# A change to a kernel

A Trainium2 kernel in raw Bass. Each change is traced through the code before it is run; then its result is given, and at the end why.

## The inputs

From the reference program:

~~~python
D_MODEL = 1024
BATCH = 1
SEQ = 128
DEPTH = 1
DEC_BATCH = 1
DEC_SEQ = 128
PAST_LEN = 128
GRID_W = 64
N_HEADS_ATT = 8
N_KV_HEADS = 2
GQA_GROUP = N_HEADS_ATT // N_KV_HEADS
DH_ATT = 64
D_ATT = N_HEADS_ATT * DH_ATT
ROPE_THETA = 10000.0
Q_BLOCK = 128
N_HEADS_M = 4
DH_M = 128
D_M = N_HEADS_M * DH_M
CHUNK = 128
D_MIX = D_ATT + D_M
N_GATE_COLS = 4 * N_HEADS_M
P_IN = D_ATT + 2 * N_KV_HEADS * DH_ATT + 4 * D_M + N_GATE_COLS
N_EXPERTS = 64
TOP_K = 8
N_GROUPS = 8
TOPK_GROUPS = 4
D_EXPERT = 256
ROUTED_SCALE = 2.5
TOKEN_BLOCK = 128
EPS = 1e-6
NEG_INIT = -1e30
kernel_name = "hybrid_mlstm_gqa_moe_diffusion_step"
_drawn_inputs = setup_inputs
def setup_inputs(seed: int = 0) -> dict:
    key = jax.random.key(seed)
    ks = jax.random.split(key, 32)
    nrm = lambda i, shape, s=1.0: jax.random.normal(ks[i], shape, jnp.float32) * s
    d = D_MODEL
    return {
        "x_prompt": nrm(0, (BATCH, SEQ, d)),
        "x_sample": nrm(1, (DEC_BATCH, DEC_SEQ, d)),
        "cache_attn_k": nrm(2, (DEC_BATCH, DEPTH, N_KV_HEADS, PAST_LEN, DH_ATT)),
        "cache_attn_v": nrm(3, (DEC_BATCH, DEPTH, N_KV_HEADS, PAST_LEN, DH_ATT)),
        "state_mlstm_c": nrm(4, (DEC_BATCH, DEPTH, 2, N_HEADS_M, DH_M, DH_M), 0.1),
        "state_mlstm_n": nrm(5, (DEC_BATCH, DEPTH, 2, N_HEADS_M, DH_M), 0.1),
        "state_mlstm_m": nrm(6, (DEC_BATCH, DEPTH, 2, N_HEADS_M), 0.5),
        "c": nrm(7, (DEC_BATCH, d)),
        "c_ctx": nrm(8, (d,)),
        "w_mod": nrm(9, (DEPTH, d, 6 * d), 0.3 * d ** -0.5),
        "b_mod": nrm(10, (DEPTH, 6 * d), 0.02),
        "norm1_w": 1.0 + nrm(11, (DEPTH, d), 0.05),
        "norm2_w": 1.0 + nrm(12, (DEPTH, d), 0.05),
        "w_in": nrm(13, (DEPTH, d, P_IN), d ** -0.5),
        "q_norm_w": 1.0 + nrm(14, (DEPTH, DH_ATT), 0.05),
        "k_norm_w": 1.0 + nrm(15, (DEPTH, DH_ATT), 0.05),
        "b_gates": nrm(16, (DEPTH, 2, 2, N_HEADS_M), 0.1) + jnp.array([0.0, 3.0], jnp.float32)[None, :, None, None],
        "m_norm_w": 1.0 + nrm(17, (DEPTH, D_M), 0.05),
        "w_out": nrm(18, (DEPTH, D_MIX, d), D_MIX ** -0.5),
        "router_w": nrm(19, (DEPTH, d, N_EXPERTS), d ** -0.5),
        "router_bias": nrm(20, (DEPTH, N_EXPERTS), 0.01),
        "w_gate": nrm(21, (DEPTH, N_EXPERTS, d, D_EXPERT), d ** -0.5),
        "w_up": nrm(22, (DEPTH, N_EXPERTS, d, D_EXPERT), d ** -0.5),
        "w_down": nrm(23, (DEPTH, N_EXPERTS, D_EXPERT, d), D_EXPERT ** -0.5),
        "ws_gate": nrm(24, (DEPTH, d, D_EXPERT), d ** -0.5),
        "ws_up": nrm(25, (DEPTH, d, D_EXPERT), d ** -0.5),
        "ws_down": nrm(26, (DEPTH, D_EXPERT, d), D_EXPERT ** -0.5),
    }
def setup_inputs(seed=0):
    import zlib
    import numpy as np
    out = dict(_drawn_inputs(seed))
    spreads = {}
    factors = {'cache_attn_k': 4.052,
     'cache_attn_v': 4.055,
     'state_mlstm_c': 5.06,
     'state_mlstm_n': 8.0,
     'state_mlstm_m': 7.33,
     'q_norm_w': 8.0,
     'm_norm_w': 8.0,
     'router_bias': 2.764}
    for name, (base, spread) in spreads.items():
        noise = np.random.default_rng([zlib.crc32(name.encode()), seed]).standard_normal(out[name].shape)
        drawn = base * np.exp(spread * noise) if base else spread * noise
        out[name] = __import__('jax').numpy.asarray(drawn.astype(out[name].dtype))
    for name, factor in factors.items():
        out[name] = (out[name] * factor).astype(out[name].dtype)
    return out
~~~

## The kernel

This version passes the check below. Parts that the changes do not touch are left out, as marked.

~~~python
from contextlib import ExitStack
import numpy as np
import concourse.bass as bass
from concourse import mybir
F32 = mybir.dt.float32
F32R = mybir.dt.float32r
I32 = mybir.dt.int32
ALU = mybir.AluOpType
ACT = mybir.ActivationFunctionType
AX = mybir.AxisListType
P = 128
NST = 2
D = 1024
KD = D // P
NH, NKV, DH = 8, 2, 64
GQ = NH // NKV
NM, DM = 4, 128
NE, TOPK, NG, TOPG = 64, 8, 8, 4
GE = NE // NG
FE = 256
JF = FE // P
# ... lines 22 to 24 left out
ROUTED_SCALE = 2.5
# ... lines 26 to 28 left out
CHUNKS = [(0, 512), (512, 272), (784, 512), (1296, 512), (1808, 512), (2320, 512)]
HEADS = [[0, 2, 4, 6, 1, 3, 5, 7], [0, 2, 1, 3, 4, 6, 5, 7]]
ROWS = 40
CAP = 64
ROUNDS = NST * P // CAP
EW = KD * FE
SLOT = 3 * EW
# ... lines 36 to 41 stand in the diff
    with ctx:
        early = ExitStack()
        late = ExitStack()
        def sb(name, shape, dt=F32, where=ctx):
            return where.enter_context(nc.sbuf_tensor(name, shape, dt))
        def sem(name):
            return ctx.enter_context(nc.semaphore(name))
        def bc(ap, axis, shape):
            return ap.unsqueeze(axis).to_broadcast(shape)
        bank = [ctx.enter_context(nc.psum_tensor(f"bank{b}", [P, 512], F32)) for b in range(8)]
        filled = [sem(f"bank{b}_filled") for b in range(8)]
# ... lines 53 to 59 stand in the diff
                     "pj5_0:4 pj5_1:5 bm0_0:6 bm0_1:7 pv0:0 pt1_0:1 pt1_1:2 pt1_2:3 pt1_3:4 rg2_0:5 rg2_1:6 "
# ... lines 61 to 67 stand in the diff
        for name, b, reads in plan:
            before[name] = n_drain[b]
# ... lines 70 to 72 left out
        def claim(name):
            if before[name]:
                nc.tensor.wait_ge(drained[where[name]], before[name])
            return bank[where[name]]
        def complete(name, ins):
            ins.then_inc(filled[where[name]], 1)
        def product(eng, name):
            eng.wait_ge(filled[where[name]], fills[name])
            return bank[where[name]]
        def drain(name, ins):
            ins.then_inc(drained[where[name]], 1)
        def evacuated(eng, name):
            eng.wait_ge(drained[where[name]], drains[name])
        ring = sb("ring", [P, NSLOT * SLOT])
        xt = sb("xt", [P, NST, D])
# ... lines 88 to 95 left out
        ccol = sb("ccol", [P, NST, KD])
# ... lines 97 to 101 left out
        modc = sb("modc", [P, 2, KD, NST])
# ... lines 103 to 128 left out
        m0 = sb("m0", [ROWS, 1], where=early)
# ... lines 130 to 148 left out
        ws = sb("ws", [P, SLOT], where=late)
        before_tok = sb("before_tok", [P, P], where=late)
        iota = sb("iota", [P, CAP], where=late)
        hhi = sb("hhi", [P, NST, KD, P], F32R, where=late)
        hlo = sb("hlo", [P, NST, KD, P], F32R, where=late)
        pone = sb("pone", [P, NST, 2, CAP], F32R, where=late)
# ... lines 155 to 160 left out
        yhi = sb("yhi", [P, 2, 512], F32R, where=late)
        ylo = sb("ylo", [P, 2, 512], F32R, where=late)
        sc = sb("sc", [P, NST, NE], where=late)
# ... lines 164 to 169 left out
        gmask = sb("gmask", [P, NST, 2, NG], where=late)
        bm = sb("bm", [P, NST, NE], where=late)
        brep = sb("brep", [P, NST, NE], where=late)
# ... lines 173 to 180 stand in the diff
        sact = xn[:, 512:1024].rearrange("p (j n) -> p j n", j=JF)
        outb = xn[:, :].rearrange("p (s d) -> p s d", s=NST)
        late.close()
        x_loaded, c_loaded, col_loaded = sem("x_loaded"), sem("c_loaded"), sem("col_loaded")
        chunk_loaded = [sem(f"chunk_loaded{i}") for i in range(4)]
# ... lines 186 to 192 stand in the diff
        sq_ready, ms_ready, sd_ready, xn_ready = sem("sq_ready"), sem("ms_ready"), sem("sd_ready"), sem("xn_ready")
        ab_ready, ab2_ready = sem("ab_ready"), sem("ab2_ready")
        qk_ms, qk_sd = sem("qk_ms"), sem("qk_sd")
        qk_ready = sem("qk_ready")
        kout_ready = sem("kout_ready")
        gates_in, lf_abs, lf_exp, lf_ln, rows_in, rows_exp, m0_set = (
            sem("gates_in"), sem("lf_abs"), sem("lf_exp"), sem("lf_ln"), sem("rows_in"), sem("rows_exp"), sem("m0_set"))
        mx_ready, p_exp, p_ready = sem("mx_ready"), sem("p_exp"), sem("p_ready")
        dlog_ready, dexp_ready, d_ready = sem("dlog_ready"), sem("dexp_ready"), sem("d_ready")
        kw_ready = sem("kw_ready")
        mw_loaded, state_out = sem("mw_loaded"), sem("state_out")
        h_ms, h_sd, o_sig, hm_ready = sem("h_ms"), sem("h_sd"), sem("o_sig"), sem("hm_ready")
        x1_ready = sem("x1_ready")
        score_ready, chosen_ready, posm_ready, cnt_ready = (
            sem("score_ready"), sem("chosen_ready"), sem("posm_ready"), sem("cnt_ready"))
        hhi_ready, ssil_ready, sact_ready, acc_ready = sem("hhi_ready"), sem("ssil_ready"), sem("sact_ready"), sem("acc_ready")
        dve_done, act_done, pool_done = sem("dve_done"), sem("act_done"), sem("pool_done")
        out_done = sem("out_done")
        gu_loaded = [sem(f"gu_loaded{s}") for s in range(NSLOT)]
        dn_loaded = [sem(f"dn_loaded{s}") for s in range(NSLOT)]
        one_ready, one_used = sem("one_ready"), sem("one_used")
        x_filled = [sem(f"xe_filled{i}") for i in range(2)]
        x_copied = [sem(f"xe_copied{i}") for i in range(2)]
        t_filled, t_copied = sem("t_filled"), sem("t_copied")
# ... lines 217 to 222 stand in the diff
            seen[key] += 1
            ins.then_inc(s, 1)
# ... lines 225 to 232 left out
        mod_first = {}
        proj_chunk = {}
        last_use = []
        used = 0
        for what in ("A0", "A1", 0, 1, 2, 3, "g1", 4, "m0", "m1", 5, "g2"):
# ... lines 238 to 242 left out
            else:
                lo, w = CHUNKS[what]
# ... lines 245 to 267 left out
        def _(sp):
            def chunk_free(i):
                if isinstance(last_use[i], str):
                    product(sp, last_use[i])
                else:
                    sp.wait_ge(chunk_used, last_use[i])
            def load_chunk(i):
                if i >= 4:
                    chunk_free(i - 4)
                for src, off, w in loads[i]:
# ... lines 278 to 285 stand in the diff
                sp.dma_start(ring[:, s * SLOT:s * SLOT + EW], gate_dram[e]).then_inc(gu_loaded[s], 16)
                sp.dma_start(ring[:, s * SLOT + EW:s * SLOT + 2 * EW], up_dram[e]).then_inc(gu_loaded[s], 16)
            def load_down(s, e):
                sp.dma_start(ring[:, s * SLOT + 2 * EW:(s + 1) * SLOT], down_dram[e]).then_inc(dn_loaded[s], 16)
# ... lines 290 to 294 left out
            product(sp, "y1_1")
# ... lines 296 to 307 stand in the diff
                    for s in (2 * pr, 2 * pr + 1):
                        load_gate_up(s, e0 + s)
                    sp.wait_ge(y_filled, done * 2 + (2 * pr + 2))
# ... lines 311 to 314 left out
            sp.wait_ge(cnt_ready, 1)
            cnt = sp.value_load(cint[0:1, 0:1], min_val=0, max_val=NST * P)
            for r in range(1, ROUNDS):
# ... lines 318 to 327 stand in the diff
                then_wait(pool, "pool", pool_done, ins)
            chain(pool.memset(ident[:, :], 0.0))
            pool.affine_select(out=ident[:, :], in_=ident[:, :], compare_op=ALU.not_equal, fill=1.0, base=0,
                               pattern=[[-1, P]], channel_multiplier=1).then_inc(consts, 1)
            pool.memset(ones[:, :], 1.0).then_inc(consts, 1)
# ... lines 333 to 388 left out
            pool.affine_select(out=before_tok[:, :], in_=before_tok[:, :], compare_op=ALU.is_gt, fill=0.0, base=0,
                               pattern=[[1, P]], channel_multiplier=-1).then_inc(late_consts, 1)
            pool.iota(iota[:, :], [[1, CAP]], base=0, channel_multiplier=0,
                      allow_small_or_imprecise_dtypes=True).then_inc(late_consts, 1)
# ... lines 393 to 400 stand in the diff
            def chunk_ready(i):
# ... lines 402 to 417 left out
            def mod_columns(name, buf):
                evacuated(pe, f"r{name}_0")
                evacuated(pe, f"r{name}_1")
                prod = f"c{name}" if name[0] == "A" else f"cM{name[1]}"
                ps = claim(prod)
                for k in range(KD):
                    ins = mm(ps[:, NST * k:NST * k + NST], rsb[0:BROW, buf, k::KD], pick[0:BROW, :, 0],
                             start=True, stop=True)
                complete(prod, ins)
# ... lines 427 to 435 left out
            def transpose_tokens(prefix, ready, count):
                pe.wait_ge(ready, count)
                for b in range(4):
                    ps = claim(f"{prefix}{b}")
                    for k in range(4):
                        ins = nc.tensor.transpose(ps[:, k * P:k * P + P], xnv[:, b % 2, 4 * (b // 2) + k, :], ident[:, :])
                    complete(f"{prefix}{b}", ins)
            def project(c):
                lo, w = CHUNKS[c]
                chunk_ready(proj_chunk[c])
                wv = chunk(proj_chunk[c])[:, 0:KD * w].rearrange("p (k n) -> p k n", k=KD)
# ... lines 447 to 452 stand in the diff
                pe.wait_ge(qk_ready, s + 1)
# ... lines 454 to 554 left out
            def m_out_transposes(s):
                pe.wait_ge(hm_ready, s + 1)
                ps = claim(f"hm{s}")
# ... lines 558 to 573 stand in the diff
            pe.wait_ge(gates_in, 1)
            ps = claim("gatesT")
# ... lines 576 to 621 left out
            for s in range(NST):
# ... lines 623 to 625 left out
                for n in range(2):
                    ps = claim(f"y{s}_{n}")
                    for k in range(KD):
                        ins = mm(ps[:, :], hT[:, k, s * P:s * P + P], wout[:, k, 512 * n:512 * n + 512],
                                 start=(k == 0), stop=(k == KD - 1))
# ... lines 631 to 642 stand in the diff
            for s in range(NST):
                for a in range(2):
                    ps = claim(f"hb{s}_{a}")
# ... lines 646 to 659 stand in the diff
            mm(ps[:, NE:2 * NE], ones[:, :], chosen[:, 0, :], start=True, stop=False)
            mm(ps[:, NE:2 * NE], before_tok[:, :], chosen[:, 1, :], start=False, stop=True)
            mm(ps[:, 2 * NE:3 * NE], ones[:, :], chosen[:, 0, :], start=True, stop=False)
# ... lines 663 to 677 stand in the diff
                    pe.wait_ge(posm_ready, 1)
                ps = bank[7] if half == 0 else bank[4]
                for k in range(4):
                    kk = 4 * half + k
                    for i, (s, h) in enumerate(((0, hhi), (0, hlo), (1, hhi), (1, hlo))):
                        ins = mm(ps[:, k * P:k * P + P], h[:, s, kk, :], pone[:, s, :, :].rearrange("p a b -> p (a b)"), start=(i == 0), stop=(i == 3))
                ins.then_inc(x_filled[half], 1)
            def slots_to_tokens(e, pair_no):
                pe.wait_ge(one_ready, pair_no + 1)
                for s in range(NST):
                    nc.tensor.transpose(bank[5][:, s * P:s * P + P], pone_f(s), ident[:, :])
                for s in range(NST):
                    ins = mm(bank[5][:, 256:258], pone_f(s), gate[:, s, bass.ds(e, 2)], start=(s == 0), stop=(s == 1))
# ... lines 691 to 701 stand in the diff
                        w = ring[:, base:base + 2 * EW].rearrange("p (g k f) -> p g k f", g=2, k=KD)[:, :, k, :]
# ... lines 703 to 764 stand in the diff
            pe.wait_ge(cnt_ready, 1)
# ... lines 766 to 769 left out
            pe.sem_inc(all_done, 1)
# ... lines 771 to 780 stand in the diff
            act.wait_ge(c_loaded, 32)
# ... lines 782 to 788 stand in the diff
                A(rstd[:, i, :], ss[:, i, :], ACT.Sqrt).then_inc(sd_ready, 1)
            def layer_input(prefix, a, b):
                for n in (1, 3):
# ... lines 792 to 796 left out
                    drain(f"{prefix}{n}", ins)
            def copy_out(name, dst, cols_=slice(0, 512), src_shape=None, **kw_):
# ... lines 799 to 802 left out
                drain(name, A(dst, src, ACT.Copy, **kw_))
# ... lines 804 to 812 stand in the diff
            def proj_out(c):
                lo, w = CHUNKS[c]
                copy_out(f"pj{c}_1", proj[:, 1, lo:lo + w], slice(0, w))
            def softmax_exp(s):
                nk = (s + 1) * P
                per = 512 // nk
                for h in range(NH):
# ... lines 820 to 827 left out
                    if h % per == per - 1:
                        drain(name, ins)
# ... lines 830 to 909 left out
            A(sc[:, :, :].rearrange("p s e -> p (s e)"), ps[:, 0:2 * NE], ACT.Sigmoid).then_inc(score_ready, 1)
            act.wait_ge(score_ready, 1)
            act.sem_inc(drained[where["rt"]], 1)
            for s in range(NST):
                for a in range(2):
                    ps = product(act, f"hb{s}_{a}")
                    drain(f"hb{s}_{a}", A(hhi[:, s, 4 * a:4 * a + 4, :], ps[:, :].rearrange("p (a b) -> p a b", a=4), ACT.Copy))
            ps = product(act, "sg")
            drain("sg", A(ssil[:, :, :], ps[:, :].rearrange("p (a b) -> p a b", a=JF), ACT.Silu))
            def gathered(half, n):
# ... lines 920 to 941 stand in the diff
            cnt = act.value_load(cint[0:1, 0:1], min_val=0, max_val=NST * P)
# ... lines 943 to 946 left out
        def _(dve):
            V = nc.vector
            def chain(ins):
                then_wait(dve, "dve", dve_done, ins)
# ... lines 951 to 956 left out
            def token_norm(i):
                dve.wait_ge(sq_ready, 2 * (i + 1))
                V.tensor_scalar(ss[:, i, :], ss[:, i, :], 1.0 / D, EPS, ALU.mult, ALU.add).then_inc(ms_ready, 1)
                dve.wait_ge(sd_ready, i + 1)
                chain(V.reciprocal(rstd[:, i, :], rstd[:, i, :]))
                for s in range(NST):
                    V.tensor_scalar(xnv[:, s, :, :], xt[:, s, :].rearrange("t (p k) -> t k p", k=KD),
                                    rstd[:, i, s:s + 1], None, ALU.mult).then_inc(xn_ready, 1)
            def rows_out(name, buf):
                ps = product(dve, f"r{name}_0")
                drain(f"r{name}_0", V.tensor_copy(rsb[0:BROW, buf, 0:512], ps[0:BROW, :]))
            def mod_vector(name, q, j, mc):
                ps = product(dve, name)
                drain(name, V.tensor_tensor(mc[:, q, :, :], ps[:, 0:KD * NST].rearrange("p (k s) -> p k s", k=KD),
                                            bc(bcol[:, j, :], 2, [P, KD, NST]), ALU.add))
            def mod_scale(name, i, mc, ac, ready):
                evacuated(dve, name)
                V.scalar_tensor_tensor(out=ac[:, :, :], in0=mc[:, 1, :, :], scalar=1.0,
                                       in1=bc(ncol[:, i, :], 2, [P, KD, NST]), op0=ALU.add, op1=ALU.mult).then_inc(ready, 1)
                dve.wait_ge(ready, 1)
            def layer_input(prefix, a, b):
                for n in (0, 2):
                    ps = product(dve, f"{prefix}{n}")
                    for i in range(4):
                        k = 4 * (n // 2) + i
# ... lines 982 to 992 stand in the diff
            layer_input("xT", acol, modc)
            def proj_out(c):
                lo, w = CHUNKS[c]
                ps = product(dve, f"pj{c}_0")
                drain(f"pj{c}_0", V.tensor_copy(proj[:, 0, lo:lo + w], ps[:, 0:w]))
            def qk_norm(s):
# ... lines 999 to 1004 left out
                V.tensor_scalar(ssq[:, :], ssq[:, :], 1.0 / DH, EPS, ALU.mult, ALU.add).then_inc(qk_ms, 1)
# ... lines 1006 to 1063 left out
            def softmax_norm(s):
# ... lines 1065 to 1067 left out
                pv = pw[:, 0:NH * nk].rearrange("p (h k) -> p h k", k=nk)
# ... lines 1069 to 1222 left out
            drain("nT", V.tensor_copy(nst[:, :], ps[0:NH, 0:P]))
            dve.wait_ge(o_sig, 2)
            heads_out(1)
            for s in range(NST):
                for n in range(2):
# ... lines 1228 to 1231 left out
                    drain(f"y{s}_{n}", ins)
                    evacuated(dve, f"y{s}_{n}")
                    V.tensor_tensor(xt[:, s, w], xt[:, s, w], gb[:, s, w], ALU.add).then_inc(x1_ready, 1)
# ... lines 1235 to 1241 stand in the diff
                    ins = V.max(b8[:, s, g, :], bi[:, s, g * GE:(g + 1) * GE])
            chain(ins)
            chain(V.tensor_tensor(gs[:, :, :], b8[:, :, :, 0], b8[:, :, :, 1], ALU.add))
            for s in range(NST):
# ... lines 1246 to 1256 left out
                chain(V.tensor_tensor(grp(bm), grp(bm), bc(gmask[:, s, 1, :], 2, [P, NG, GE]), ALU.add))
                chain(V.max(b8b[:, s, :], bm[:, s, :]))
# ... lines 1259 to 1271 stand in the diff
                    dve.wait_ge(drained[where[f"hb{s}_{a}"]], drains[f"hb{s}_{a}"] - 1)
                    v = slice(4 * a, 4 * a + 4)
                    ins = V.tensor_tensor(hlo[:, s, v, :], ps[:, :].rearrange("p (a b) -> p a b", a=4),
                                          hhi[:, s, v, :].bitcast(F32), ALU.subtract)
# ... lines 1276 to 1335 stand in the diff
                with dve.If(cnt > r * overflow_at):
                    all_pairs(r)
# ... lines 1338 to 1345 stand in the diff
_OUTS = [("y_prompt", (1, P, D)), ("y_sample", (1, P, D)), ("new_attn_k", (1, 1, NKV, P, DH)),
# ... lines 1347 to 1353 left out
    for axis, where in enumerate((tok // GRID_W, tok % GRID_W)):
# ... lines 1355 to 1374 left out
~~~

## The check

Each version is built for the chip and then run in the instruction-level simulator with its race detector on. The run must end, and the outputs must be finite and agree with the reference within bounds. A version can fail by a data race, a semaphore race, a deadlock, NaN or inf, wrong values, a read of memory that it has not written, or a refusal by the build. The simulator fills memory that was never written with NaN and refuses most reads of bytes that still belong to an earlier tile.

## Change 1, to the kernel above

~~~diff
--- before.py
+++ after.py
@@ -36,6 +36,7 @@
 NSLOT = 4
 CT = 4
 BROW = P // CT * (CT - 1) + NST
+SPANS = [(1, 4), (4, 8), (8, NE // 4 - 1)]
 CH = 4096
 def build(nc, t, o, overflow_at=CAP):
     ctx = ExitStack()
@@ -53,7 +54,7 @@
         drained = [sem(f"bank{b}_drained") for b in range(8)]
         def banks(text):
             return [(name, int(b), 1) for name, b in (item.split(":") for item in text.split())]
-        plan = banks("xT0:0 xT1:1 xT2:2 xT3:3 rA0_0:4 rA0_1:5 rA1_0:6 rA1_1:7 cA0:4 cA1:5 "
+        plan = banks("rA0_0:4 rA0_1:5 cA0:6 xT0:0 xT1:1 xT2:2 xT3:3 rA1_0:7 rA1_1:4 cA1:5 "
                      "pj0_0:0 pj0_1:1 pj1_0:2 pj1_1:3 pj2_0:0 pj2_1:1 gatesT:5 pj3_0:2 pj3_1:3 aq0:6 ak0:7 "
                      "rg1_0:4 rg1_1:5 cols:6 s0_0:7 s0_1:4 pj4_0:0 pj4_1:1 aq1:5 ak1:6 qm0:2 km0:3 rm0_0:7 rm0_1:4 "
                      "s1_0:0 s1_1:1 s1_2:2 s1_3:3 cM0:5 rm1_0:6 rm1_1:7 pt0_0:4 pt0_1:5 st0:6 cM1:7 "
@@ -61,7 +62,7 @@
                      "qm1:7 km1:0 pv1:1 nd0_0:2 nd0_1:3 den0:4 st1:5 bm1_0:6 bm1_1:7 c0:0 c1:1 in_0:2 in_1:3 "
                      "gg1_0:4 gg1_1:5 gg1_2:6 gg1_3:7 nT:0 nd1_0:1 nd1_1:2 den1:3 hm0:4 y0_0:5 y0_1:6 hm1:7 "
                      "y1_0:0 y1_1:4 gg2_0:1 gg2_1:2 gg2_2:3 gg2_3:7 x2T0:5 x2T1:6 x2T2:0 x2T3:4 rt:5")
-        plan += [("hb0_0", 6, 2), ("hb0_1", 4, 2), ("hb1_0", 0, 2), ("hb1_1", 1, 2), ("sg", 2, 1), ("su", 3, 1),
+        plan += [("hb0_0", 6, 2), ("hb0_1", 4, 2), ("hb1_0", 0, 2), ("hb1_1", 1, 2), ("sg", 2, 1),
                  ("pos", 7, 1)]
         where, fills, drains, before = {}, {}, {}, {}
         n_fill, n_drain = [0] * 8, [0] * 8
@@ -173,8 +174,8 @@
         b8b = sb("b8b", [P, NST, 8], where=late)
         chosen = sb("chosen", [P, NST, NE], where=late)
         gsum = sb("gsum", [P, NST, 2], where=late)
-        gate = sb("gate", [P, NST, NE + 2], where=late)
-        posm = sb("posm", [P, NE + 2, NST], where=late)
+        gate = sb("gate", [P, NST, NE], where=late)
+        posm = sb("posm", [P, NE, NST], where=late)
         cmax = sb("cmax", [P, 1], where=late)
         cint = sb("cint", [P, 1], I32, where=late)
         ssil = xn[:, 0:512].rearrange("p (j n) -> p j n", j=JF)
@@ -186,7 +187,7 @@
         chunk_used = sem("chunk_used")
         wout_loaded = sem("wout_loaded")
         qk_loaded, grow_loaded, ml_loaded, cm_loaded = sem("qk_loaded"), sem("grow_loaded"), sem("ml_loaded"), sem("cm_loaded")
-        ws_loaded, rt_loaded = sem("ws_loaded"), sem("rt_loaded")
+        wsg_loaded, ws_loaded, rt_loaded = sem("wsg_loaded"), sem("ws_loaded"), sem("rt_loaded")
         consts, const_masks, pick_ready = sem("consts"), sem("const_masks"), sem("pick_ready")
         late_consts = sem("late_consts")
         c_exp, c_silu = sem("c_exp"), sem("c_silu")
@@ -217,6 +218,7 @@
         e_filled, e_silu, e_act = sem("e_filled"), sem("e_silu"), sem("e_act")
         a_filled, a_copied = sem("a_filled"), sem("a_copied")
         y_filled, y_hi, y_lo = sem("y_filled"), sem("y_hi"), sem("y_lo")
+        gate_ready, su_filled = sem("gate_ready"), sem("su_filled")
         c_used, all_done, final_ready = sem("c_used"), sem("all_done"), sem("final_ready")
         seen = {"dve": 0, "act": 0, "pool": 0}
         def then_wait(eng, key, s, ins):
@@ -278,8 +280,13 @@
                     kk, n = src.shape[1], src.shape[2]
                     dst = chunk(i)[:, 0:kk * w].rearrange("p (k n) -> p k n", k=kk)[:, :, off:off + n]
                     sp.dma_start(dst, src).then_inc(chunk_loaded[i % 4], 16)
+            sp.dma_start(ccol[:, 0, :], t["c_ctx"].rearrange("(p k) -> p k", k=KD)).then_inc(c_loaded, 16)
+            sp.dma_start(ccol[:, 1, :], t["c"][0].rearrange("(p k) -> p k", k=KD)).then_inc(c_loaded, 16)
             for i in range(N_LOADS):
-                if i == proj_chunk[5]:
+                if i == mod_first["A1"]:
+                    sp.dma_start(xt[:, 0, :], t["x_prompt"][0]).then_inc(x_loaded, 16)
+                    sp.dma_start(xt[:, 1, :], t["x_sample"][0]).then_inc(x_loaded, 16)
+                if i == mod_first["m0"]:
                     sp.dma_start(wout, t["w_out"][0].rearrange("(k p) n -> p k n", p=P)).then_inc(wout_loaded, 16)
                 load_chunk(i)
             def load_gate_up(s, e):
@@ -296,12 +303,12 @@
             sp.wait_ge(state_out, 16 * 6)
             sp.wait_ge(drained[where["y1_1"]], drains["y1_1"])
             sp.wait_ge(x1_ready, 4)
-            sp.dma_start(ws[:, 0:EW], t["ws_gate"][0].rearrange("(p k) f -> p (k f)", k=KD)).then_inc(ws_loaded, 16)
-            sp.dma_start(ws[:, EW:2 * EW], t["ws_up"][0].rearrange("(p k) f -> p (k f)", k=KD)).then_inc(ws_loaded, 16)
-            sp.dma_start(ws[:, 2 * EW:3 * EW], t["ws_down"][0].rearrange("(p j) n -> p (j n)", j=JF)).then_inc(ws_loaded, 16)
+            sp.dma_start(ws[:, 0:EW], t["ws_gate"][0].rearrange("(p k) f -> p (k f)", k=KD)).then_inc(wsg_loaded, 16)
             for s in range(2, NSLOT):
                 load_gate_up(s, s)
                 load_down(s, s)
+            sp.dma_start(ws[:, EW:2 * EW], t["ws_up"][0].rearrange("(p k) f -> p (k f)", k=KD)).then_inc(ws_loaded, 16)
+            sp.dma_start(ws[:, 2 * EW:3 * EW], t["ws_down"][0].rearrange("(p j) n -> p (j n)", j=JF)).then_inc(ws_loaded, 16)
             def refill(e0, done):
                 for pr in range(NSLOT // 2):
                     sp.wait_ge(e_filled, done + (pr + 1))
@@ -318,10 +325,11 @@
                 with sp.If(cnt > r * overflow_at):
                     with sp.Fori(0, NE // NSLOT) as g:
                         refill(g * NSLOT, g * (NSLOT // 2) + (r * NE - NSLOT) // 2)
-            sp.wait_ge(final_ready, 4)
-            sp.dma_start(o["y_prompt"][0], outb[:, 0, :]).then_inc(out_done, 16)
-            sp.dma_start(o["y_sample"][0], outb[:, 1, :]).then_inc(out_done, 16)
-            sp.wait_ge(out_done, 32)
+            for i, (n, s) in enumerate(((1, 0), (1, 1), (0, 0), (0, 1))):
+                w = slice(512 * n, 512 * n + 512)
+                sp.wait_ge(final_ready, i + 1)
+                sp.dma_start(o["y_sample" if s else "y_prompt"][0][:, w], outb[:, s, w]).then_inc(out_done, 16)
+            sp.wait_ge(out_done, 64)
         @block.gpsimd
         def _(pool):
             def chain(ins):
@@ -393,8 +401,6 @@
             chain(pool.memset(tri[:, :, :], 1.0))
             pool.affine_select(out=tri[:, :, :], in_=tri[:, :, :], compare_op=ALU.is_gt, fill=0.0, base=0,
                                pattern=[[1, NG], [-1, NG]], channel_multiplier=0).then_inc(late_consts, 1)
-            pool.memset(posm[:, :, :], -1.0).then_inc(late_consts, 1)
-            pool.memset(gate[:, :, :], 0.0).then_inc(late_consts, 1)
         @block.tensor
         def _(pe):
             mm = nc.tensor.matmul
@@ -447,6 +453,8 @@
                 for s in range(NST):
                     ps = claim(f"pj{c}_{s}")
                     for k in range(KD):
+                        if c == 0 and k % 4 == 0:
+                            evacuated(pe, f"xT{s + k // 2}")
                         ins = mm(ps[:, 0:w], hT[:, k, s * P:s * P + P], wv[:, k, :], start=(k == 0), stop=(k == KD - 1))
                     complete(f"pj{c}_{s}", ins)
             def qk_transposes(s):
@@ -558,16 +566,14 @@
                 for h in range(NM):
                     ins = nc.tensor.transpose(ps[:, h * P:h * P + P], hs[:, s, h * DM:h * DM + DM], ident[:, :])
                 complete(f"hm{s}", ins)
-            pe.wait_ge(consts, 2)
-            transpose_tokens("xT", xn_ready, 2)
             pe.wait_ge(c_silu, 1)
             pe.wait_ge(pick_ready, 2)
             mod_rows("A0")
+            mod_columns("A0", 0)
+            pe.wait_ge(consts, 2)
+            transpose_tokens("xT", xn_ready, 2)
             mod_rows("A1")
-            mod_columns("A0", 0)
             mod_columns("A1", 1)
-            for b in range(4):
-                evacuated(pe, f"xT{b}")
             project(0)
             project(1)
             project(2)
@@ -631,12 +637,12 @@
                     complete(f"y{s}_{n}", ins)
             mod_spread("g2", 1)
             transpose_tokens("x2T", xn_ready, 4)
-            for b in range(4):
-                evacuated(pe, f"x2T{b}")
             pe.wait_ge(rt_loaded, 32)
             ps = claim("rt")
             for s in range(NST):
                 for k in range(KD):
+                    if k % 4 == 0:
+                        evacuated(pe, f"x2T{s + k // 2}")
                     ins = mm(ps[:, s * NE:(s + 1) * NE], hT[:, k, s * P:s * P + P], rw[:, k, :],
                              start=(k == 0), stop=(k == KD - 1))
             complete("rt", ins)
@@ -646,14 +652,14 @@
                     for k in range(4):
                         ins = nc.tensor.transpose(ps[:, k * P:k * P + P], hT[:, 4 * a + k, s * P:s * P + P], ident[:, :])
                     complete(f"hb{s}_{a}", ins)
-            pe.wait_ge(ws_loaded, 48)
-            for name, off in (("sg", 0), ("su", EW)):
-                ps = claim(name)
+            def shared_product(ps, off):
                 w = ws[:, off:off + EW].rearrange("p (k f) -> p k f", k=KD)
                 for j in range(JF):
                     for k in range(KD):
                         ins = mm(ps[:, j * 256:(j + 1) * 256], w[:, k, j::JF], hT[:, k, :], start=(k == 0), stop=(k == KD - 1))
-                complete(name, ins)
+                return ins
+            pe.wait_ge(wsg_loaded, 16)
+            complete("sg", shared_product(claim("sg"), 0))
             pe.wait_ge(chosen_ready, 1)
             ps = claim("pos")
             mm(ps[:, 0:NE], before_tok[:, :], chosen[:, 0, :], start=True, stop=True)
@@ -663,15 +669,20 @@
             ins = mm(ps[:, 2 * NE:3 * NE], ones[:, :], chosen[:, 1, :], start=False, stop=True)
             complete("pos", ins)
             acc = [[bank[0], bank[1]], [bank[2], bank[3]]]
-            pe.wait_ge(sact_ready, 1)
-            for name in ("hb1_0", "hb1_1", "sg", "su"):
+            for name in ("hb1_0", "hb1_1", "sg"):
                 evacuated(pe, name)
-            wd = ws[:, 2 * EW:].rearrange("p (j n) -> p j n", j=JF)
-            for s in range(NST):
-                for n in range(2):
-                    for j in range(JF):
-                        mm(acc[s][n][:, :], sact[:, j, s * P:s * P + P], wd[:, j, 512 * n:512 * n + 512],
-                           start=(j == 0), stop=False, skip_group_check=True)
+            def shared_up(gathers):
+                pe.wait_ge(x_copied[0], gathers)
+                pe.wait_ge(ws_loaded, 32)
+                shared_product(bank[7], EW).then_inc(su_filled, 1)
+                pe.wait_ge(sact_ready, 1)
+            def shared_down():
+                wd = ws[:, 2 * EW:].rearrange("p (j n) -> p j n", j=JF)
+                for s in range(NST):
+                    for n in range(2):
+                        for j in range(JF):
+                            mm(acc[s][n][:, :], sact[:, j, s * P:s * P + P], wd[:, j, 512 * n:512 * n + 512],
+                               start=False, stop=False, skip_group_check=True)
             def gather(half, pair_no):
                 if half == 0:
                     pe.wait_ge(one_ready, pair_no + 1)
@@ -691,11 +702,11 @@
                 ins.then_inc(t_filled, 1)
             def pone_f(s):
                 return pone[:, s, :, :].rearrange("p a b -> p (a b)").bitcast(F32)
-            def gate_up(par, n_pair, n_gather, n_load):
+            def gate_up(par, n_pair, n_load):
                 for j in range(2):
                     pe.wait_ge(gu_loaded[2 * par + j], n_load * 32 + 32)
-                pe.wait_ge(x_copied[0], n_gather + 1)
-                pe.wait_ge(x_copied[1], n_gather + 1)
+                pe.wait_ge(x_copied[0], n_pair + 1)
+                pe.wait_ge(x_copied[1], n_pair + 1)
                 for k in range(KD):
                     for j in range(2):
                         base = (2 * par + j) * SLOT
@@ -703,62 +714,69 @@
                         ins = mm(bank[6][j * CAP:(j + 1) * CAP, :], xe[:, k, j * CAP:(j + 1) * CAP], w,
                                  start=(k == 0), stop=(k == KD - 1))
                 ins.then_inc(e_filled, 1)
-            def combine(par, n_pair):
+            def combine(par, n_pair, first=False):
                 for i, n in enumerate((1, 0)):
                     pe.wait_ge(y_hi, n_pair * 2 + (i + 1))
                     pe.wait_ge(y_lo, n_pair * 2 + (i + 1))
                     for s in range(NST):
                         for y in (yhi, ylo):
                             ins = mm(acc[s][n][:, :], ptone[:, par, s * P:s * P + P], y[:, n, :],
-                                     start=False, stop=False, skip_group_check=True)
+                                     start=(first and y is yhi), stop=False, skip_group_check=True)
                 ins.then_inc(c_used, 1)
-            def down(par, n_pair, n_gather, n_load):
+            def down(par, n_pair, n_load, last):
                 for i, n in enumerate((1, 0)):
                     if i == 0:
                         for j in range(2):
                             pe.wait_ge(dn_loaded[2 * par + j], n_load * 16 + 16)
                         pe.wait_ge(a_copied, n_pair + 1)
-                        pe.wait_ge(t_copied, n_gather + 2)
-                    else:
-                        pe.wait_ge(x_copied[1], n_gather + 2)
+                        if not last:
+                            pe.wait_ge(t_copied, n_pair + 2)
+                    elif not last:
+                        pe.wait_ge(x_copied[1], n_pair + 2)
                     for f in range(JF):
                         for j in range(2):
                             wdn = expert_tiles(2 * par + j)[2]
                             ins = mm(bank[4 + n][j * CAP:(j + 1) * CAP, :], actT[:, f, j * CAP:(j + 1) * CAP],
                                      wdn[:, f, 512 * n:512 * n + 512], start=(f == 0), stop=(f == JF - 1))
                     ins.then_inc(y_filled, 1)
-            def pair(par, e, n_pair, n_gather, n_load, before):
-                gate_up(par, n_pair, n_gather, n_load)
+            def pair(par, e, n_pair, n_load, before=True, starts=False, last=False):
+                gate_up(par, n_pair, n_load)
                 if before:
-                    combine(1 - par, n_pair - 1)
-                slots_to_tokens(e + 2, n_gather + 1)
-                gather(0, n_gather + 1)
+                    combine(1 - par, n_pair - 1, starts)
+                if not last:
+                    slots_to_tokens(e + 2, n_pair + 1)
+                    gather(0, n_pair + 1)
                 pe.wait_ge(e_act, n_pair + 1)
                 for f in range(JF):
                     ins = nc.tensor.transpose(bank[6][:, f * P:f * P + P], act_e[:, f::JF], ident[:, :])
                 ins.then_inc(a_filled, 1)
-                gather(1, n_gather + 1)
-                down(par, n_pair, n_gather, n_load)
+                if not last:
+                    gather(1, n_pair + 1)
+                down(par, n_pair, n_load, last)
             def all_pairs(r):
-                pairs, gathers = r * (NE // 2), r * (NE // 2 + 1)
+                pairs = r * (NE // 2)
                 if r == 0:
                     pe.wait_ge(hhi_ready, 1)
                     for name in ("rt", "hb0_0", "hb0_1", "pos"):
                         evacuated(pe, name)
-                else:
-                    pe.wait_ge(t_copied, gathers)
-                    pe.wait_ge(x_copied[0], gathers)
-                    pe.wait_ge(x_copied[1], gathers)
-                slots_to_tokens(0, gathers)
-                gather(0, gathers)
-                gather(1, gathers)
-                pe.wait_ge(t_copied, gathers + 1)
+                gather(0, pairs)
+                gather(1, pairs)
+                pe.wait_ge(gate_ready, 1)
+                slots_to_tokens(0, pairs)
+                pe.wait_ge(t_copied, pairs + 1)
                 for par in range(2):
-                    pair(par, 2 * par, par + pairs, par + gathers, r * (NE // 4), par > 0)
-                with pe.Fori(1, NE // 4) as it:
-                    for par in range(2):
-                        done = it * 2 + par
-                        pair(par, it * 4 + 2 * par, done + pairs, done + gathers, it + r * (NE // 4), True)
+                    pair(par, 2 * par, par + pairs, r * (NE // 4), before=par > 0, starts=(r == 0))
+                for lo, hi in SPANS:
+                    if r == 0 and lo == SPANS[1][0]:
+                        shared_up(2 * lo + 1)
+                    if r == 0 and lo == SPANS[2][0]:
+                        shared_down()
+                    with pe.Fori(lo, hi) as it:
+                        for par in range(2):
+                            pair(par, it * 4 + 2 * par, it * 2 + par + pairs, it + r * (NE // 4))
+                for par in range(2):
+                    n = NE // 2 - 2 + par
+                    pair(par, 2 * n, n + pairs, (r + 1) * (NE // 4) - 1, last=par == 1)
                 combine(1, pairs + NE // 2 - 1)
                 pe.wait_ge(c_used, pairs + NE // 2)
             all_pairs(0)
@@ -771,10 +789,6 @@
         @block.scalar
         def _(act):
             A = nc.scalar.activation
-            act.dma_start(ccol[:, 0, :], t["c_ctx"].rearrange("(p k) -> p k", k=KD)).then_inc(c_loaded, 16)
-            act.dma_start(ccol[:, 1, :], t["c"][0].rearrange("(p k) -> p k", k=KD)).then_inc(c_loaded, 16)
-            act.dma_start(xt[:, 0, :], t["x_prompt"][0]).then_inc(x_loaded, 16)
-            act.dma_start(xt[:, 1, :], t["x_sample"][0]).then_inc(x_loaded, 16)
             act.dma_start(bcol[:, :, :], t["b_mod"][0].rearrange("(j p k) -> p j k", j=6, k=KD)).then_inc(col_loaded, 16)
             act.dma_start(ncol[:, 0, :], t["norm1_w"][0].rearrange("(p k) -> p k", k=KD)).then_inc(col_loaded, 16)
             act.dma_start(ncol[:, 1, :], t["norm2_w"][0].rearrange("(p k) -> p k", k=KD)).then_inc(col_loaded, 16)
@@ -782,7 +796,9 @@
             A(cexp[:, :, :], ccol[:, :, :], ACT.Exp, scale=-1.0).then_inc(c_exp, 1)
             def token_norm(i):
                 for s in range(NST):
-                    if i == 1:
+                    if i == 0:
+                        act.wait_ge(x_loaded, 32)
+                    else:
                         act.wait_ge(x1_ready, 2 * (s + 1))
                     A(xnv[:, s, :, :], xt[:, s, :], ACT.Square, accum_out=ss[:, i, s:s + 1]).then_inc(sq_ready, 1)
                 act.wait_ge(ms_ready, i + 1)
@@ -804,9 +820,8 @@
             def rows_out(name, buf):
                 ps = product(act, f"r{name}_1")
                 drain(f"r{name}_1", A(rsb[0:BROW, buf, 512:1024], ps[0:BROW, :], ACT.Copy))
-            act.wait_ge(x_loaded, 32)
+            rows_out("A0", 0)
             token_norm(0)
-            rows_out("A0", 0)
             rows_out("A1", 1)
             act.wait_ge(ab_ready, 1)
             layer_input("xT", acol, modc)
@@ -920,22 +935,24 @@
                 act.wait_ge(x_filled[half], n)
                 A(xe[:, 4 * half:4 * half + 4, :], bank[7 if half == 0 else 4][:, :].rearrange("p (a b) -> p a b", a=4),
                   ACT.Copy).then_inc(x_copied[half], 1)
-            def pair(par, n_pair, n_gather):
+            def pair(par, n_pair, last=False):
                 act.wait_ge(e_filled, n_pair + 1)
                 A(sil[:, :], bank[6][:, 0:FE], ACT.Silu).then_inc(e_silu, 1)
-                gathered(0, n_gather + 2)
-                gathered(1, n_gather + 2)
+                if not last:
+                    gathered(0, n_pair + 2)
+                    gathered(1, n_pair + 2)
                 for i, n in enumerate((1, 0)):
                     act.wait_ge(y_filled, n_pair * 2 + (i + 1))
                     A(yhi[:, n, :], bank[4 + n][:, :], ACT.Copy, scale=gslot[:, par:par + 1]).then_inc(y_hi, 1)
             def all_pairs(r):
-                n_g = r * (NE // 2 + 1)
-                gathered(0, n_g + 1)
-                gathered(1, n_g + 1)
-                with act.Fori(0, NE // 4) as it:
+                pairs = r * (NE // 2)
+                gathered(0, pairs + 1)
+                gathered(1, pairs + 1)
+                with act.Fori(0, NE // 4 - 1) as it:
                     for par in range(2):
-                        done = it * 2 + par
-                        pair(par, done + r * (NE // 2), done + n_g)
+                        pair(par, it * 2 + (par + pairs))
+                for par in range(2):
+                    pair(par, NE // 2 - 2 + par + pairs, last=par == 1)
             evacuated(act, "pos")
             all_pairs(0)
             act.wait_ge(cnt_ready, 1)
@@ -982,11 +999,11 @@
                         ins = V.tensor_scalar(hT[:, k, 0:P], ps[:, i * P:i * P + P],
                                               a[:, k, 0:1], b[:, 0, k, 0:1], ALU.mult, ALU.add)
                     drain(f"{prefix}{n}", ins)
+            rows_out("A0", 0)
+            dve.wait_ge(col_loaded, 48)
+            mod_vector("cA0", 0, 0, modc)
             token_norm(0)
-            dve.wait_ge(col_loaded, 48)
-            rows_out("A0", 0)
             rows_out("A1", 1)
-            mod_vector("cA0", 0, 0, modc)
             mod_vector("cA1", 1, 1, modc)
             evacuated(dve, "cA0")
             mod_scale("cA1", 0, modc, acol, ab_ready)
@@ -1235,7 +1252,7 @@
             token_norm(1)
             layer_input("x2T", acol2, modc2)
             dve.wait_ge(score_ready, 1)
-            dve.wait_ge(late_consts, 5)
+            dve.wait_ge(late_consts, 3)
             chain(V.tensor_tensor(bi[:, :, :], sc[:, :, :], bc(rb[:, :], 1, [P, NST, NE]), ALU.add))
             for s in range(NST):
                 for g in range(NG):
@@ -1259,13 +1276,6 @@
                 chain(V.match_replace(brep[:, s, :], b8b[:, s, :], bm[:, s, :], 3.0e38))
             chain(V.tensor_tensor(chosen[:, :, :], brep[:, :, :], bm[:, :, :], ALU.not_equal))
             V.sem_inc(chosen_ready, 1)
-            gv = gate[:, :, 0:NE]
-            chain(V.tensor_tensor(gv, sc[:, :, :], chosen[:, :, :], ALU.mult))
-            chain(V.tensor_reduce(gsum[:, :, 0], gv, AX.X, ALU.add))
-            chain(V.reciprocal(gsum[:, :, 1], gsum[:, :, 0]))
-            for s in range(NST):
-                ins = V.tensor_scalar(gate[:, s, 0:NE], gate[:, s, 0:NE], gsum[:, s, 1:2], ROUTED_SCALE, ALU.mult, ALU.mult)
-            chain(ins)
             for s in range(NST):
                 for a in range(2):
                     ps = product(dve, f"hb{s}_{a}")
@@ -1276,60 +1286,73 @@
                     drain(f"hb{s}_{a}", ins)
             evacuated(dve, "hb1_1")
             V.sem_inc(hhi_ready, 1)
+            def one_hots(e):
+                pv = posm[:, bass.ds(e, 2), :]
+                V.tensor_tensor(pone[:, :, :, :].rearrange("p s e c -> p e s c"), bc(iota[:, :], 1, [P, 4, CAP]).rearrange("p (a b) c -> p a b c", a=2),
+                                bc(pv, 3, [P, 2, NST, CAP]), ALU.is_equal).then_inc(one_ready, 1)
             ps = product(dve, "pos")
             pm = posm[:, 0:NE, :].rearrange("p e s -> p s e")
             chain(V.scalar_tensor_tensor(out=pm, in0=ps[:, 0:2 * NE].rearrange("p (s e) -> p s e", s=2), scalar=1.0,
                                          in1=chosen[:, :, :], op0=ALU.add, op1=ALU.mult))
-            chain(V.tensor_scalar(pm, pm, -1.0, None, ALU.add))
+            V.tensor_scalar(pm, pm, -1.0, None, ALU.add).then_inc(posm_ready, 1)
+            dve.wait_ge(posm_ready, 1)
+            one_hots(0)
             chain(V.tensor_reduce(cmax[:, :], ps[:, 2 * NE:3 * NE], AX.X, ALU.max))
             chain(V.tensor_copy(cint[:, :], cmax[:, :]))
             V.sem_inc(cnt_ready, 1)
-            V.sem_inc(posm_ready, 1)
             V.sem_inc(drained[where["pos"]], 1)
-            def one_hots(e):
-                pv = posm[:, bass.ds(e, 2), :]
-                V.tensor_tensor(pone[:, :, :, :].rearrange("p s e c -> p e s c"), bc(iota[:, :], 1, [P, 4, CAP]).rearrange("p (a b) c -> p a b c", a=2),
-                                bc(pv, 3, [P, 2, NST, CAP]), ALU.is_equal).then_inc(one_ready, 1)
-            one_hots(0)
-            ps = product(dve, "su")
-            evacuated(dve, "sg")
-            drain("su", V.tensor_tensor(sact[:, :, :], ps[:, :].rearrange("p (a b) -> p a b", a=JF), ssil[:, :, :], ALU.mult))
-            evacuated(dve, "su")
-            V.sem_inc(sact_ready, 1)
+            gv = gate[:, :, :]
+            chain(V.tensor_tensor(gv, sc[:, :, :], chosen[:, :, :], ALU.mult))
+            chain(V.tensor_reduce(gsum[:, :, 0], gv, AX.X, ALU.add))
+            chain(V.reciprocal(gsum[:, :, 1], gsum[:, :, 0]))
+            for s in range(NST):
+                ins = V.tensor_scalar(gate[:, s, :], gate[:, s, :], gsum[:, s, 1:2], ROUTED_SCALE, ALU.mult, ALU.mult)
+            ins.then_inc(gate_ready, 1)
             def turned(par):
                 V.tensor_copy(ptone[:, par, :], bank[5][:, 0:256])
                 V.tensor_copy(gslot[0:CAP, par:par + 1], bank[5][0:CAP, 256:257])
                 V.tensor_copy(gslot[CAP:P, par:par + 1], bank[5][CAP:P, 257:258]).then_inc(t_copied, 1)
-            def pair(par, e, n_pair, n_gather):
-                dve.wait_ge(x_filled[1], n_gather + 1)
-                one_hots(e + 2)
+            def pair(par, e, n_pair, last=False):
+                if not last:
+                    dve.wait_ge(x_filled[1], n_pair + 1)
+                    dve.wait_ge(t_filled, n_pair + 1)
+                    one_hots(e + 2)
                 dve.wait_ge(e_silu, n_pair + 1)
                 V.tensor_tensor(act_e[:, :], bank[6][:, FE:2 * FE], sil[:, :], ALU.mult).then_inc(e_act, 1)
-                dve.wait_ge(t_filled, n_gather + 2)
-                turned(1 - par)
+                if not last:
+                    dve.wait_ge(t_filled, n_pair + 2)
+                    turned(1 - par)
                 dve.wait_ge(a_filled, n_pair + 1)
                 V.tensor_copy(actT[:, :, :].rearrange("p a b -> p (a b)"), bank[6][:, 0:JF * 2 * CAP]).then_inc(a_copied, 1)
                 for i, n in enumerate((1, 0)):
                     dve.wait_ge(y_hi, n_pair * 2 + (i + 1))
                     V.scalar_tensor_tensor(out=ylo[:, n, :], in0=bank[4 + n][:, :], scalar=gslot[:, par:par + 1],
                                            in1=yhi[:, n, :].bitcast(F32), op0=ALU.mult, op1=ALU.subtract).then_inc(y_lo, 1)
+            def shared_act():
+                dve.wait_ge(su_filled, 1)
+                evacuated(dve, "sg")
+                V.tensor_tensor(sact[:, :, :], bank[7][:, :].rearrange("p (a b) -> p a b", a=JF), ssil[:, :, :],
+                                ALU.mult).then_inc(sact_ready, 1)
             def all_pairs(r):
-                n_g = r * (NE // 2 + 1)
+                pairs = r * (NE // 2)
                 if r:
-                    dve.wait_ge(one_ready, n_g)
-                    chain_free = V.tensor_scalar(posm[:, :, :], posm[:, :, :], -float(CAP), None, ALU.add)
-                    chain_free.then_inc(posm_ready, 1)
+                    dve.wait_ge(one_ready, pairs)
+                    V.tensor_scalar(posm[:, :, :], posm[:, :, :], -float(CAP), None, ALU.add).then_inc(posm_ready, 1)
                     dve.wait_ge(posm_ready, r + 1)
-                    dve.wait_ge(x_filled[1], n_g)
+                    dve.wait_ge(x_filled[1], pairs)
+                    dve.wait_ge(t_filled, pairs)
                     one_hots(0)
-                dve.wait_ge(t_filled, n_g + 1)
-                if r:
-                    dve.wait_ge(c_used, r * (NE // 2))
+                dve.wait_ge(t_filled, pairs + 1)
                 turned(0)
-                with dve.Fori(0, NE // 4) as it:
-                    for par in range(2):
-                        done = it * 2 + par
-                        pair(par, it * 4 + 2 * par, done + r * (NE // 2), done + n_g)
+                for lo, hi in [(0, SPANS[0][1])] + SPANS[1:]:
+                    if r == 0 and lo == SPANS[1][0]:
+                        shared_act()
+                    with dve.Fori(lo, hi) as it:
+                        for par in range(2):
+                            pair(par, it * 4 + 2 * par, it * 2 + (par + pairs))
+                for par in range(2):
+                    n = NE // 2 - 2 + par
+                    pair(par, 2 * n, n + pairs, last=par == 1)
             all_pairs(0)
             cnt = dve.value_load(cint[0:1, 0:1], min_val=0, max_val=NST * P)
             for r in range(1, ROUNDS):
@@ -1338,8 +1361,8 @@
             dve.wait_ge(all_done, 1)
             for i in range(4):
                 evacuated(dve, f"gg2_{i}")
-            for s in range(NST):
-                for n in range(2):
+            for n in (1, 0):
+                for s in range(NST):
                     w = slice(512 * n, 512 * n + 512)
                     chain(V.tensor_tensor(outb[:, s, w], bank[2 * s + n][:, :], gb[:, s, w], ALU.mult))
                     V.tensor_tensor(outb[:, s, w], outb[:, s, w], xt[:, s, w], ALU.add).then_inc(final_ready, 1)
~~~

### Trace

1. Hunks in order.
- Constants: `SPANS` = (1,4), (4,8), (8,15).
- Plan: A0/A1/xT banks reassigned, with cA0 on 6, rA1_0 on 7, rA1_1 on 4 and cA1 on 5. `su` (bank 3) is dropped.
- `gate` and `posm` lose two expert columns.
- New semaphores: `wsg_loaded`, `gate_ready`, `su_filled`.
- SP: `ccol` and `xt` loads move here; `wout` load moves to `mod_first["m0"]`; the `ws` load is split; the output leaves in four quarters.
- Pool: the two memsets of `posm` and `gate` go.
- PE: A0 precedes the xT transposes; evacuation waits move into `project(0)` and `rt`; `su` goes to bank 7 in mid-loop; the shared down product accumulates in mid-loop; the last two pairs are peeled and the dummy gather is gone.
- ACT and DVE: matching reorder and peel; gate arithmetic comes later; final loop order is n then s.

2. Start-up banks. Issue order on PE is now rA0, cA0, xT0..3, rA1, cA1, pj0. Per bank: 4 has rA0_0, rA1_1, rg1_0; 5 has rA0_1, cA1, gatesT; 6 has cA0, aq0; 7 has rA1_0, ak0. The plan lists them in that order, so `fills` and `before` agree. `claim("rA1_1")` waits for the DVE copy of rA0_0, and `claim("cA1")` for the ACT copy of rA0_1.

3. Can start-up deadlock? ACT now runs `rows_out("A0", 0)` before `token_norm(0)`. It needs PE's `mod_rows("A0")`, which needs `c_silu` and `pick_ready`, neither behind token_norm in the printed lines. PE's `mod_columns("A0", 0)` needs both rows_out drains, which open ACT and DVE. DVE then drains cA0 and enters token_norm, as does ACT. `xn_ready` reaches 2, PE transposes, then A1 runs. On SP, `xt` is issued at `mod_first["A1"]`. A0 is 1024 by 1024, or 8192 words per partition, two chunks of CH = 4096, so this is about load 2, before any `chunk_free` wait (those begin at i = 4). No cycle. The body that fills `mod_first` is left out; its key names come from the printed tuple.

4. Who orders `xt` and `ccol`? `act.wait_ge(x_loaded, 32)` stands in `token_norm(0)` before the Square, and DVE reads `xt` after `sq_ready`. `c_loaded` 32 still gates `cexp`. Both are full counts, the only value that the Trainium skill's DMA page accepts as all data landed.

5. Finer evacuation. Transpose b covers token tile b%2 and k group b//2. `evacuated(pe, f"xT{s + k // 2}")` gives xT{s} at k=0 and xT{s+2} at k=4: the four values of `hT[:, k..]` about to be read. The same holds for x2T under `rt`. After s=1 all four are waited, so projects 1 onward and the hb transposes are covered.

6. Does the earlier `wout` load hit live data? `wout` is defined in left-out lines. Its size is 8·1024 = 8192 words. Ring holds 4·6144 = 24576 words and the four chunks 4·4096 = 16384, leaving exactly 8192. This fits a tail that no chunk uses, but the definition is not visible.

7. Removed memsets. `late_consts` keeps before_tok, iota and tri: three, matching `wait_ge(late_consts, 3)`. Are the dropped columns or initial values read? The largest non-last pair is n=30, e=60, so `one_hots(62)` and `slots_to_tokens(62)` touch 62..63, within NE=64. `pm` writes all of `posm`; `gv` writes all of `gate` before `gate_ready`, which PE awaits before its first read. DVE has passed the Pool increments before either write, so the late memory is already released. Closed.

8. Pair counters. Per round: one_hots 1+31 = 32, and likewise gathers, slots and turned. Pair 0: `gate_up` needs x_copied ≥ 1; DVE waits x_filled[1] ≥ 1 and t_filled ≥ 1, then one_ready becomes 2; PE slots make t_filled 2; DVE `turned(1)` makes t_copied 2, which `down` awaits as n_pair+2. Pair 8 (it=4): x_copied ≥ 9, t_filled ≥ 9 before one_hots, t_copied ≥ 10 in down. Pair 31 is last: x_copied ≥ 32, no gather, no turned. Load index is 15, so `gu_loaded` ≥ 512, the sixteenth load. c_used: 31 combines inside pairs plus the last = 32.

9. `pone` reuse. Initial order is gather 0, gather 1, slots; later it is slots, gather 0, gather 1. DVE now waits on both `x_filled[1]` and `t_filled` before rewriting, so either order is covered. The PE page states that matmuls complete in program order, so the last increment covers earlier reads.

10. `ptone`, `gslot` and bank 5. `turned(1-par)` in pair n waits t_filled n+2, issued on PE after `combine(1-par, n-1)`, so its reads are finished. At a new round `turned(0)` without the old `c_used` wait rewrites `ptone[:,0]`, last read by combine of pair 30, long before the new slots. `gslot` column 0 was last read in pair 30, by ACT and then by DVE; DVE had waited ACT's `y_hi`, and its own read is covered because PE's `combine(0, 30)` waits `y_lo` before the new slots, whose `t_filled` DVE awaits. In pair 31, down writes bank 5 after `combine(0, 30)` waited y_hi and y_lo at 62. Bank 4 closes the same way.

11. Shared up product on bank 7. Before the span at 4, PE has made 1+8 = 9 gathers, and `shared_up(9)` waits `x_copied[0]` ≥ 9, so ACT's read of bank 7 is done. DVE reaches `shared_act` after pair 7; its y waits depend on work PE issued earlier. PE then waits `sact_ready` before any new gather into bank 7. SP issues `ws_up` and `ws_down` before refills, so `ws_loaded` 32 needs nothing from the stalled PE. `hT` is read again here; no printed late line writes it.

12. Accumulators. The first combine is in pair 1 with `starts=True`: yhi starts, ylo accumulates, for each of four banks. `shared_down` adds with start=False after pair 15, as the sum allows any order. The Trainium skill's PSUM page says a start clears bits over the whole bank; each accumulator owns a bank, so nothing else is cleared.

13. Bank 3 lost its `su` claim, which waited for gg2_2 to be drained. Who frees bank 3 now? Bank 7's `claim("pos")` still waits for gg2_3, and the start in bank 3 follows y_hi and y_lo of pair 0, from ACT and DVE instructions far after any gg2 copy. Both engines are strict FIFO by the PSUM page, and earlier copies lie behind the ones that signalled. The gg2 copy lines are left out, but the score and gather chain comes after them on both engines.

14. Round 1. `posm_ready` ≥ 2 precedes one_hots; `one_ready` ≥ 32 retires old reads of `posm`. PE reuses bank 7 and bank 4 after x_copied 32 and the final combine's y waits.

15. Output. DVE writes (n,s) = (1,0), (1,1), (0,0), (0,1); SP uses the same order, with `final_ready` 1..4 and `out_done` 64. `outb` overlays `xn`; `sact` was last read before `all_done`.

16. Weighing. No fault appears in the printed lines. The riskiest access is the first write of bank 3 without `su`, closed by the y_hi/y_lo waits on in-order engines; next is bank 7's loan, closed by `x_copied[0]` ≥ 9 and `sact_ready`. What remains is the unseen definition of `wout`. The forecast is a pass.

Verdict before the run: it passes the check (chance of passing: 86 in 100).

### Result

The version passed the check.

## Why change 1 passed

A near version failed with a semaphore race:

~~~text
SemaphoreRace: PE (I-1179) waits for semaphore $129 ws_loaded >= 16, which can be met by SP (I-104) (incremented it to 16) and also by SP (I-112) (incremented it to 48): on hardware the wait may pass after either.
~~~

From that version to this one:

~~~diff
--- before.py
+++ after.py
@@ -188,5 +188,5 @@
         wout_loaded = sem("wout_loaded")
         qk_loaded, grow_loaded, ml_loaded, cm_loaded = sem("qk_loaded"), sem("grow_loaded"), sem("ml_loaded"), sem("cm_loaded")
-        ws_loaded, rt_loaded = sem("ws_loaded"), sem("rt_loaded")
+        wsg_loaded, ws_loaded, rt_loaded = sem("wsg_loaded"), sem("ws_loaded"), sem("rt_loaded")
         consts, const_masks, pick_ready = sem("consts"), sem("const_masks"), sem("pick_ready")
         late_consts = sem("late_consts")
@@ -304,5 +304,5 @@
             sp.wait_ge(drained[where["y1_1"]], drains["y1_1"])
             sp.wait_ge(x1_ready, 4)
-            sp.dma_start(ws[:, 0:EW], t["ws_gate"][0].rearrange("(p k) f -> p (k f)", k=KD)).then_inc(ws_loaded, 16)
+            sp.dma_start(ws[:, 0:EW], t["ws_gate"][0].rearrange("(p k) f -> p (k f)", k=KD)).then_inc(wsg_loaded, 16)
             for s in range(2, NSLOT):
                 load_gate_up(s, s)
@@ -659,5 +659,5 @@
                         ins = mm(ps[:, j * 256:(j + 1) * 256], w[:, k, j::JF], hT[:, k, :], start=(k == 0), stop=(k == KD - 1))
                 return ins
-            pe.wait_ge(ws_loaded, 16)
+            pe.wait_ge(wsg_loaded, 16)
             complete("sg", shared_product(claim("sg"), 0))
             pe.wait_ge(chosen_ready, 1)
@@ -674,5 +674,5 @@
             def shared_up(gathers):
                 pe.wait_ge(x_copied[0], gathers)
-                pe.wait_ge(ws_loaded, 48)
+                pe.wait_ge(ws_loaded, 32)
                 shared_product(bank[7], EW).then_inc(su_filled, 1)
                 pe.wait_ge(sact_ready, 1)
~~~

The riskiest spot is the split load of `ws`. `complete("sg", shared_product(claim("sg"), 0))` now starts after the gate third alone, while the up and down thirds are queued later by SP. `pe.wait_ge(wsg_loaded, 16)` keeps this right: `wsg_loaded` has one DMA, so 16 can only mean the gate weights landed. `pe.wait_ge(ws_loaded, 32)` is the whole total of the two remaining DMAs (2 × 16), so it too has one meaning.

The near version put all three DMAs on `ws_loaded` and waited for 16, then 48. Its message names PE (I-1179) waiting for `ws_loaded >= 16`, which SP (I-104) meets at 16 and SP (I-112) at 48. I-104 is likely the gate load and I-112 one of the later two.

The deciding rule is in the message, a wait that different increments can meet. The Trainium skill's DMA page gives the chip side: DMAs in flight on one semaphore can fill each other's count, and completion is not in issue order. On a chip PE could then read unlanded gate weights (not run). The kernel before the change shared `ws_loaded` safely, because its only printed wait was `pe.wait_ge(ws_loaded, 48)`, the total of all three.

The trace in hindsight. The forecast was right. One detail is false: step 1 says that the xT banks were reassigned, but both plans put xT0 to xT3 on banks 0 to 3 and only their place in the order moves. Step 11 looks at `ws_loaded` 32 only for deadlock and does not ask whether 32 is the full total; it rightly finds that bank 7 is free at `x_copied[0]` ≥ 9 (1 + 8 gathers, recounted). Step 1 lists `wsg_loaded`, but no step asks what `pe.wait_ge(wsg_loaded, 16)` excludes; the full-count rule is applied only to `xt` and `ccol`, in step 4. Step 6 rested on the unseen definition of `wout`, step 13 on unseen gg2 copies, step 3 partly on the unseen body that fills `mod_first`. The pass settles these doubts for the simulator only.

To carry over. When one wait for several DMAs is split into an early and a late wait, check that each wait equals the full total of its own semaphore at that point, or that every increment it does not count is ordered after the wait or after the increments it counts; a partial count on a semaphore shared with later DMAs that are ordered after neither names no particular load.
